# A change to a kernel

A Trainium2 kernel in raw Bass. Each change is traced through the code before it is run; then its result is given, and at the end why.

## The inputs

From the reference program:

~~~python
D_MODEL = 1024
BATCH = 1
SEQ = 2048
DEPTH = 1
HEAD_DIM = 64
MIX_WIDTH = D_MODEL
A_WIDTH = MIX_WIDTH // 4
A_HEADS = A_WIDTH // HEAD_DIM
CHUNK = 128
B_WIDTH = MIX_WIDTH // 2
B_HEADS = B_WIDTH // HEAD_DIM
B_KV_HEADS = B_HEADS // 4
KV_WIDTH = B_KV_HEADS * HEAD_DIM
WINDOW = 128
BLOCK = WINDOW
N_BUCKETS = 32
MAX_DISTANCE = 128
C_WIDTH = MIX_WIDTH - A_WIDTH - B_WIDTH
CONV_WIDTH = 31
IN_WIDTH = 2 * A_WIDTH + B_WIDTH + 2 * KV_WIDTH + 2 * C_WIDTH
N_EXPERTS = 32
N_GROUPS = 4
EXPERTS_PER_GROUP = N_EXPERTS // N_GROUPS
TOP_K = 2
D_EXPERT = D_MODEL // 2
MOE_BLOCK = 128
ALPHA = (2 * DEPTH) ** 0.25
BETA = (8 * DEPTH) ** -0.25
LN_EPS = 1e-5
ADA_SCALE = 0.2
NEG_INF = -1e30
kernel_name = 'hybrid_gmlp_swa_conformer_grouped_moe_encoder'
_drawn_inputs = setup_inputs
def setup_inputs(seed: int = 0) -> dict:
    key = jax.random.key(seed)
    ks = iter(jax.random.split(key, 40))
    def nrm(shape, s=1.0):
        return s * jax.random.normal(next(ks), shape, jnp.float32)
    L = DEPTH
    return {
        'x': nrm((BATCH, SEQ, D_MODEL)),
        'c': nrm((BATCH, D_MODEL)),
        'ada_w': nrm((L, D_MODEL, 6 * D_MODEL), ADA_SCALE * D_MODEL ** -0.5),
        'ada_b': nrm((L, 6 * D_MODEL), 0.02),
        'w_in': nrm((L, D_MODEL, IN_WIDTH), D_MODEL ** -0.5),
        'b_in': nrm((L, IN_WIDTH), 0.02),
        'gmlp_ln_g': 1.0 + nrm((L, A_WIDTH), 0.02),
        'gmlp_ln_b': nrm((L, A_WIDTH), 0.02),
        'gmlp_ws': nrm((L, A_HEADS, CHUNK, CHUNK), CHUNK ** -0.5),
        'gmlp_bs': 1.0 + nrm((L, A_HEADS, CHUNK), 0.02),
        'attn_sink': nrm((L, B_HEADS), 0.5),
        'conv_w': nrm((L, CONV_WIDTH, C_WIDTH), CONV_WIDTH ** -0.5),
        'conv_b': nrm((L, C_WIDTH), 0.02),
        'conv_ln_g': 1.0 + nrm((L, C_WIDTH), 0.02),
        'conv_ln_b': nrm((L, C_WIDTH), 0.02),
        'w_out': nrm((L, MIX_WIDTH, D_MODEL), BETA * MIX_WIDTH ** -0.5),
        'b_out': nrm((L, D_MODEL), 0.02),
        'ln_mix_g': 1.0 + nrm((L, D_MODEL), 0.02),
        'ln_mix_b': nrm((L, D_MODEL), 0.02),
        'w_gate': nrm((L, N_EXPERTS, D_MODEL, D_EXPERT), D_MODEL ** -0.5),
        'w_up': nrm((L, N_EXPERTS, D_MODEL, D_EXPERT), D_MODEL ** -0.5),
        'w_down': nrm((L, N_EXPERTS, D_EXPERT, D_MODEL), BETA * D_EXPERT ** -0.5),
        'ln_ffn_g': 1.0 + nrm((L, D_MODEL), 0.02),
        'ln_ffn_b': nrm((L, D_MODEL), 0.02),
        'rel_bias': nrm((N_BUCKETS, B_HEADS), 0.5),
        'router_w': nrm((D_MODEL, N_EXPERTS), D_MODEL ** -0.5),
        'router_bias': nrm((N_EXPERTS,), 0.01),
    }
def setup_inputs(seed=0):
    import zlib
    import numpy as np
    out = dict(_drawn_inputs(seed))
    spreads = {}
    factors = {'gmlp_ln_g': 3.631,
     'gmlp_ln_b': 4.599,
     'gmlp_bs': 3.406,
     'attn_sink': 8.0,
     'conv_ln_g': 3.731,
     'conv_ln_b': 6.593,
     'ln_ffn_g': 2.827,
     'ln_ffn_b': 2.91}
    for name, (base, spread) in spreads.items():
        noise = np.random.default_rng([zlib.crc32(name.encode()), seed]).standard_normal(out[name].shape)
        drawn = base * np.exp(spread * noise) if base else spread * noise
        out[name] = __import__('jax').numpy.asarray(drawn.astype(out[name].dtype))
    for name, factor in factors.items():
        out[name] = (out[name] * factor).astype(out[name].dtype)
    return out
~~~

## The kernel

This version passes the check below. Parts that the changes do not touch are left out, as marked.

~~~python
import math
from contextlib import ExitStack
import numpy as np
import concourse.bass as bass
from concourse import mybir
ALU = mybir.AluOpType
ACT = mybir.ActivationFunctionType
AX = mybir.AxisListType
F32 = mybir.dt.float32
F32R = mybir.dt.float32r
I32 = mybir.dt.int32
P = 128
D = 1024
SEQ = 2048
TILES = SEQ // P
DC = D // P
HD = 64
A_W, A_HEADS = 256, 4
B_W, B_HEADS, KV_HEADS = 512, 8, 2
C_W, TAPS = 256, 31
HALO = TAPS // 2
CC = C_W // P
# ... lines 23 to 29 left out
N_BUCKETS, MAX_DISTANCE = 32, 128
# ... lines 31 to 36 left out
HALF = 512
ROWS = 32
# ... lines 39 to 50 left out
GU_SLOTS, DOWN_SLOTS = 3, 2
GU_BY_ACT, GU_BY_DVE = (1, 3, 5, 7), (0, 2, 4, 6)
# ... lines 53 to 59 stand in the diff
                  ("group_tie", GROUPS * GROUPS), ("e_plus_1", E), ("e_from_32", E), ("block_starts", SLOTS - 1),
                  ("minus_half", 1), ("masked", 1), ("list_column", 2), ("gu_slot_steps", E), ("eps", 1),
# ... lines 62 to 100 left out
    half, exact = N_BUCKETS // 2, N_BUCKETS // 4
# ... lines 102 to 114 left out
    def one(self):
        self.n += 1
        return 1
# ... lines 118 to 126 left out
    if any(not isinstance(value, int) for _, value in waits):
        engine.wait_ge(*met)
    for sem, value in waits:
# ... lines 130 to 132 left out
GATE, VALUE, SGU_V, SGU_U, KEY, VAL, QUERY = range(7)
CHUNK_KINDS = ((GATE, VALUE), (GATE, VALUE), (SGU_V, SGU_V), (SGU_U, SGU_U), (KEY, VAL), (QUERY, QUERY),
               (QUERY, QUERY))
CHUNK_PAIRS = len(CHUNK_KINDS)
CHUNKS = 2 * CHUNK_PAIRS
PER_HALF = 4 * CHUNK_PAIRS
UNITS = 2 * PER_HALF
MACROS = SEQ // HALF
QPAIRS = B_HEADS // 2
EDGE = 32
SPAN = SEQ // 2
CONV_FIRST = (0, SPAN - EDGE // 2)
CONV_COUNT = (SPAN - EDGE // 2, SPAN + EDGE // 2)
LN_WINDOWS = (((0, 512), (512, 496)), ((0, 352), (352, 344), (696, 344)))
# ... lines 147 to 153 stand in the diff
    h, r = divmod(n, PER_HALF)
    return h, r // 4, r % 4 // 2, r % 2
# ... lines 156 to 161 stand in the diff
EMPTIED_BY_DVE = (VALUE, KEY, QUERY)
QUERY_CHUNKS = slice(2 * 5, 2 * 7)
MINUS_SCALE = -HD ** -0.5
def project_tokens(nc, io, keep):
    with ExitStack() as ctx:
        def sb(name, shape, dt=F32):
            return ctx.enter_context(nc.sbuf_tensor(name, shape, dt))
        def sem(name):
            keep["done_semaphores"].append(nc.alloc_semaphore(name=name))
            return keep["done_semaphores"][-1]
        const = keep["const"]
        C = {k: const[:, a:b] for k, (a, b) in CONST.items()}
        ident = C["identity"]
        k_all, v_all, carry = keep["k_all"], keep["v_all"], keep["carry"]
        x_raw = keep["x_raw"]
        x_hi = [sb(f"x_hi_{m}", [P, DC, HALF], F32R) for m in range(2)]
        x_lo = [sb(f"x_lo_{m}", [P, DC, HALF], F32R) for m in range(2)]
        w_raw = [sb(f"w_raw_{i}", [P, DC, P]) for i in range(2)]
        w_hi = [sb(f"w_hi_{i}", [P, DC, P], F32R) for i in range(2)]
        w_lo = [sb(f"w_lo_{i}", [P, DC, P], F32R) for i in range(2)]
        sig = sb("sig", [P, 2, HALF])
        y_win = sb("y_win", [P, CC, EDGE + SPAN + EDGE // 2])
        conv = sb("conv", [P, CC, SPAN + EDGE // 2])
        gelu_v, gelu_u = sb("gelu_v", [P, 2, HALF]), sb("gelu_u", [P, 2, HALF])
# ... lines 186 to 189 left out
        tmp = sb("sgu_tmp", [P, 2, HALF])
        std = sb("conv_std", [P, SPAN + EDGE // 2])
        v_stat = sb("v_stat", [P, 4, 6])
        v_mean = sb("v_mean", [P, 4, 2])
        v_var, v_rstd = sb("v_var", [P, 4]), sb("v_rstd", [P, 4])
# ... lines 195 to 201 stand in the diff
        g_bs = sb("g_bs_rows", [P, A_HEADS, P])
        g_gain = sb("g_gain", [P, 2])
        g_shift = sb("g_shift", [P, A_W])
        g_bias = sb("g_bias", [P, 2, P])
        cw = sb("cw", [P, CC, TAPS + 3])
# ... lines 207 to 213 stand in the diff
                    conv[:, :, :].rearrange("p a b -> p (a b)")[:, 0:2 * D]]
        wo_stage = [x[:, :, :].rearrange("p a b -> p (a b)") for x in (gelu_v, v_nat)]
        wo_stage_hi = gelu_u[:, :, :].rearrange("p a b -> p (a b)")
        gain1 = tmp[:, :, :].rearrange("p a b -> p (a b)")
        ada_late = [x_raw[:, 4 * i:4 * i + 4, :].rearrange("p a b -> p (a b)") for i in range(2)]
        banks = [ctx.enter_context(nc.psum_tensor(f"proj_bank{b}", [P, HALF], F32)) for b in range(8)]
# ... lines 220 to 227 stand in the diff
            sem("late_used"), sem("rows_read"), sem("rows_ready"), sem("rows_stored"))
        toe_filled, toe_ready, toe_stored, toe_spread = (
# ... lines 230 to 234 left out
        bias_filled, bias_ready = sem("bias_filled"), sem("bias_ready")
        x_landed = [sem(f"x_landed_{i}") for i in range(4)]
        x_mod_act, x_mod_dve, x_high, x_low = sem("x_mod_act"), sem("x_mod_dve"), sem("x_high"), sem("x_low")
        w_landed = [sem(f"w_landed_{i}") for i in range(2)]
        w_high, w_low = sem("w_high"), sem("w_low")
        filled, act_emptied, dve_emptied, kq_high = (
# ... lines 241 to 246 left out
        conv_steps, dve_steps = sem("conv_steps"), sem("dve_steps")
# ... lines 248 to 250 left out
        cat_high, cat_low = sem("cat_high"), sem("cat_low")
        cat_stored = [sem(f"cat_stored_{i}") for i in range(2)]
# ... lines 253 to 258 stand in the diff
            h, m = divmod(macro, 2)
            return h * (4 + 2 * len(LN_WINDOWS[0])) + 2 * m + c
# ... lines 261 to 275 left out
        def _(sp):
            sp.dma_start(ada_c[:, :], io["c"]).then_inc(consts_landed, 16)
            sp.dma_start(const[:, :], io["const"]).then_inc(consts_landed, 16)
# ... lines 279 to 288 stand in the diff
                    sp.wait_ge(w_low, c - 1)
                sp.dma_start(w_raw[side][:, :, :].rearrange("p a b -> p (a b)"), io["w_in"][2 * p + side]
                             ).then_inc(w_landed[side], 16)
            def load_x(macro, piece):
                sp.dma_start(x_raw[:, 2 * piece:2 * piece + 2, :].rearrange("p a b -> p (a b)"),
                             io["xT"][macro, :, 2 * HALF * piece:2 * HALF * (piece + 1)]
# ... lines 295 to 301 stand in the diff
            def store_cat(index, dst):
                sp.wait_ge(cat_low, index + 1)
                for hl in range(2):
                    sp.dma_start(dst(hl), cat_stage[:, index % 2, hl, 0:dst(hl).shape[-1]] if len(dst(hl).shape) == 2
                                 else cat_stage[:, index % 2, hl, :].rearrange("p (t c) -> p t c", c=P)
                                 ).then_inc(cat_stored[index % 2], 16)
# ... lines 308 to 322 left out
            def store_q(n):
                h, p, m, side = unit_of(n)
                at = units_up_to(n, (QUERY,)) - 1
                sp.wait_ge(dve_emptied, units_up_to(n, EMPTIED_BY_DVE))
                for hl in range(2):
# ... lines 328 to 340 stand in the diff
                h, p, m, side = unit_of(n)
# ... lines 342 to 357 stand in the diff
                if h == 0 and r == 20:
# ... lines 359 to 365 stand in the diff
                if h == 0 and r == 27:
                    for piece in range(4):
                        sp.wait_ge(x_low, 2 * DC + 2 * (piece + 1))
# ... lines 369 to 372 left out
                if h == 1 and r == 6:
                    sp.wait_ge(toe_spread, 16)
                    sp.wait_ge(x_low, DC * MACROS)
# ... lines 376 to 388 left out
            for slot in range(2):
                sp.wait_ge(cat_stored[slot], 16 * N_STAGED)
                sp.wait_ge(q_stored[slot], 16 * units_up_to(UNITS - 1, (QUERY,)))
            sp.wait_ge(yc_stored, 16 * len(late_cat))
            sp.wait_ge(rows_stored, 32)
# ... lines 394 to 417 stand in the diff
                    else:
                        pe.wait_ge(dve_emptied, units_up_to(n - 3, EMPTIED_BY_DVE))
                pe.wait_ge(w_low, chunk_of(h, p, side) + 1)
                for k in range(DC):
                    if p == 0 and side == 0:
                        pe.wait_ge(x_low, DC * macro + k + 1)
                    mm(bank[:, :], w_hi[side][:, k, :], x_hi[m][:, k, :], start=(k == 0), stop=False)
                    mm(bank[:, :], w_hi[side][:, k, :], x_lo[m][:, k, :], start=False, stop=False)
                    last = mm(bank[:, :], w_lo[side][:, k, :], x_hi[m][:, k, :], start=False, stop=(k == DC - 1))
                last.then_inc(filled, 1)
# ... lines 428 to 435 stand in the diff
                    last = mm(banks[ADA_BANK][32 * q:32 * q + 32, :], ada_silu[:, k:k + 1].to_broadcast([P, 32]),
                              ada_late[i % 2][:, q * HALF:(q + 1) * HALF], start=(k == 0), stop=(k == DC - 1))
                last.then_inc(late_used, 1)
            def transpose_sgu(macro):
                pe.wait_ge(act_emptied, units_up_to(PER_HALF * (macro // 2) + 9 + 2 * (macro % 2), EMPTIED_BY_ACT))
# ... lines 441 to 447 left out
                for i in range(4):
                    for c in range(2):
                        at = (i % 2) * A_W + c * P
                        last = tr(banks[V_BANKS[i // 2]][:, at:at + P], gelu_v[:, c, i * P:(i + 1) * P], ident)
                last.then_inc(vT_filled, 1)
            def mix(macro):
                pe.wait_ge(v_norm_ready, macro + 1)
                if macro > 0:
# ... lines 456 to 462 stand in the diff
                            head = 2 * c + hh
                            last = mm(banks[MIX_BANKS[c]][HD * hh:HD * hh + HD, i * P:(i + 1) * P],
                                      v_nat[:, i, head * HD:(head + 1) * HD], g_ws[:, head, :], start=True, stop=True)
                last.then_inc(mix_filled, 1)
            def transpose_val(macro):
                pe.wait_ge(act_emptied, units_up_to(PER_HALF * (macro // 2) + 17 + 2 * (macro % 2), EMPTIED_BY_ACT))
# ... lines 469 to 488 left out
            def conv_var(h):
                for w in range(len(LN_WINDOWS[h])):
                    n = LN_WINDOWS[h][w][1]
                    pe.wait_ge(sq_ready, windows_before(h, w) + 1)
                    for c in range(CC):
# ... lines 494 to 502 stand in the diff
                    transpose_sgu(2 * h)
# ... lines 504 to 517 left out
        def _(dve):
            tt, ts, stt, copy = (nc.vector.tensor_tensor, nc.vector.tensor_scalar, nc.vector.scalar_tensor_tensor,
                                 nc.vector.tensor_copy)
            steps = Count()
            steps.begin(0)
            def after():
                dve.wait_ge(dve_steps, steps.now())
            def low(out, raw, high):
                return tt(out, raw, high, ALU.subtract)
# ... lines 527 to 551 stand in the diff
                if CHUNK_KINDS[p][side] == QUERY:
                    stt(w_lo[side][:, :, :], w_raw[side][:, :, :], MINUS_SCALE, w_hi[side][:, :, :].bitcast(F32),
# ... lines 554 to 579 stand in the diff
                        done = CC * TAPS * h + TAPS * c + tap
# ... lines 581 to 586 stand in the diff
                        else:
                            dve.wait_ge(conv_steps, done)
                            stt(out, y_source(h, c, tap), cw[:, c, tap:tap + 1], out, ALU.mult, ALU.add
                                ).then_inc(conv_steps, 1)
                        yield tap
            def normalise_sgu(macro):
                dve.wait_ge(vT_filled, macro + 1)
                for i in range(4):
                    bank = banks[V_BANKS[i // 2]]
                    last = nc.vector.bn_stats(v_stat[:, i, :], bank[:, (i % 2) * A_W:(i % 2 + 1) * A_W])
                last.then_inc(dve_steps, steps.one())
# ... lines 598 to 655 left out
            def split_yc(h):
                for w in range(len(LN_WINDOWS[h])):
                    n = LN_WINDOWS[h][w][1]
                    for c in range(CC):
                        index = yc_index(h, w, c)
                        dve.wait_ge(cat_high, index + 1)
                        low(cat_stage[:, index % 2, 1, 0:n].bitcast(F32R), conv[:, c, conv_cols(h, w)],
                            cat_stage[:, index % 2, 0, 0:n]).then_inc(cat_low, 1)
            for h in range(2):
                taps = convolve(h)
# ... lines 666 to 672 stand in the diff
                    chunk = 2 * p + side
                    bias = b_in[:, chunk:chunk + 1]
                    if kind == VALUE:
                        if h == 1 and p == 0 and m == 0:
# ... lines 677 to 683 stand in the diff
                            ).then_inc(dve_emptied, 1)
                    elif kind == KEY:
# ... lines 686 to 695 left out
                    if WO_AT <= n < WO_AT + 2 * WO_ROWS:
                        k, low_part = divmod(n - WO_AT, 2)
                        if low_part:
                            dve.wait_ge(wo_high, k + 1)
                            stage = wo_stage[k % 2]
                            low(stage.bitcast(F32R), stage, wo_stage_hi).then_inc(wo_low, 1)
# ... lines 702 to 709 left out
                    if m == 1 and next_pair(h, p)[0] < 2:
                        split_w(*next_pair(h, p), side)
# ... lines 712 to 719 stand in the diff
                        dve.wait_ge(rows_read, part + 1)
                        rows = slice(0, P // 2) if part == 0 else slice(0, P)
# ... lines 722 to 745 left out
            split_late_yc(2)
# ... lines 747 to 760 stand in the diff
            def split_w(h, p, side):
# ... lines 762 to 791 stand in the diff
                act.wait_ge(val_filled, macro + 1)
                nc.scalar.copy(v_all[:, 4 * macro:4 * macro + 4, :].rearrange("p a b -> p (a b)"),
                               banks[VAL_BANK][:, :]).then_inc(val_emptied, 1)
            def high_ya(macro):
                for c in range(2):
                    index = ya_index(macro, c)
                    act.wait_ge(ya_ready, 2 * macro + c + 1)
                    if index >= 2:
                        act.wait_ge(cat_stored[index % 2], 32 * (index // 2))
                    nc.scalar.copy(cat_stage[:, index % 2, 0, :].bitcast(F32R), gelu_u[:, c, :]).then_inc(cat_high, 1)
# ... lines 802 to 805 left out
            def root(h):
                for w in range(len(LN_WINDOWS[h])):
                    act.wait_ge(var_filled, windows_before(h, w) + 1)
                    af(std[:, conv_cols(h, w)], banks[LN_BANKS[w]][:, 0:LN_WINDOWS[h][w][1]], ACT.Sqrt,
                       bias=C["eps"]).then_inc(std_ready, 1)
# ... lines 811 to 825 left out
            def late_silu(w):
                cols, n, at = conv_cols(1, w), LN_WINDOWS[1][w][1], windows_before(1, w)
                act.wait_ge(norm_ready, at + 1)
                for c in range(CC):
                    last = af(conv[:, c, cols], conv[:, c, cols], ACT.Silu, bias=cw[:, c, TAPS + 2:TAPS + 3],
                              scale=cw[:, c, TAPS + 1:TAPS + 2])
# ... lines 832 to 835 left out
                else:
                    act.wait_ge(vT_filled, MACROS)
                    act.wait_ge(cat_low, N_STAGED)
                    act.wait_ge(dve_emptied, units_up_to(PER_HALF + 7, EMPTIED_BY_DVE))
                act.wait_ge(silu_ready, at + 1)
# ... lines 841 to 843 left out
            for n in range(UNITS):
                h, p, m, side = unit_of(n)
                r = n % PER_HALF
                if n == UNITS - 2:
                    late_silu(0)
# ... lines 849 to 860 stand in the diff
                        act.wait_ge(vT_filled, macro)
# ... lines 862 to 889 stand in the diff
                    split_w(*next_pair(h, p), side)
                if WO_AT <= n < WO_AT + 2 * WO_ROWS and (n - WO_AT) % 2 == 0:
                    k = (n - WO_AT) // 2
                    act.wait_ge(wo_scaled, k + 1)
                    if k > 0:
# ... lines 895 to 902 stand in the diff
                    for k in range(DC):
                        split_x(2, k)
                if h == 0 and r == 27:
                    for k in range(DC):
                        modulate(3, k)
                        act.wait_ge(x_mod_act, BEFORE_X2 + DC + k + 1)
# ... lines 909 to 952 left out
        def sb(name, shape, dt=F32):
            return ctx.enter_context(nc.sbuf_tensor(name, shape, dt))
        def sem(name):
            return ctx.enter_context(nc.semaphore(name))
        const = keep["const"]
        C = {k: const[:, a:b] for k, (a, b) in CONST.items()}
        ident = C["identity"]
# ... lines 960 to 1009 left out
        S = [ctx.enter_context(nc.psum_tensor(f"psum_scores{g}", [P, HALF], F32)) for g in range(2)]
# ... lines 1011 to 1021 left out
        x_landed = [sem(f"x_tile_landed_{i}") for i in range(2)]
# ... lines 1023 to 1278 left out
            def low(out, raw, high):
                return tt(out, raw, high, ALU.subtract)
# ... lines 1281 to 1339 left out
            def modulate(t):
                dve.wait_ge(xn_ready, t + 1)
                if t > 0:
                    dve.wait_ge(h2_stored, 16 * t)
                    dve.wait_ge(h2T_filled, 2 * t)
                tt(h2[:, :], xn[:, :], h2_gain[:, :], ALU.mult).then_inc(h2_steps, 1)
                dve.wait_ge(h2_steps, t + 1)
                tt(h2[:, :], h2[:, :], h2_shift[:, :], ALU.add).then_inc(h2_ready, 1)
# ... lines 1348 to 1392 left out
                def after():
                    dve.wait_ge(router_steps, n.now())
# ... lines 1395 to 1501 left out
                def after():
                    dve.wait_ge(table_steps, made.now())
# ... lines 1504 to 1737 left out
        def sb(name, shape, dt=F32):
            return ctx.enter_context(nc.sbuf_tensor(name, shape, dt))
# ... lines 1740 to 1749 left out
        def sb(name, shape, dt=F32):
            return ctx.enter_context(nc.sbuf_tensor(name, shape, dt))
        def sem(name):
            return ctx.enter_context(nc.semaphore(name))
        const = keep["const"]
        C = {k: const[:, a:b] for k, (a, b) in CONST.items()}
        ident = C["identity"]
# ... lines 1757 to 1761 left out
        xT = sb("xT", [P, DC, ROWS])
# ... lines 1763 to 1803 left out
        def blocks(engine, but=0):
# ... lines 1805 to 2142 left out
def build(nc, io):
    with ExitStack() as ctx:
# ... lines 2145 to 2157 left out
        with ExitStack() as mixing:
            keep["k_all"] = mixing.enter_context(nc.sbuf_tensor("k_all", [P, 2, SEQ], F32R))
            keep["v_all"] = mixing.enter_context(nc.sbuf_tensor("v_all", [P, TILES, KV_W], F32))
            keep["x_raw"] = mixing.enter_context(nc.sbuf_tensor("x_raw", [P, DC, HALF], F32))
            keep["q_tile"] = mixing.enter_context(nc.sbuf_tensor("q_tile", [P, 2, QPAIRS, 2, P], F32R))
            keep["band_landed"] = mixing.enter_context(nc.semaphore("band_landed"))
            keep["q_landed"] = [mixing.enter_context(nc.semaphore(f"q_landed_{i}")) for i in range(2)]
# ... lines 2165 to 2167 left out
def kernel(**inputs):
# ... lines 2169 to 2195 left out
    arrays = {
        "const": const,
        "onehot": onehot,
# ... lines 2199 to 2206 stand in the diff
        "b_in": columns(a["b_in"][0][in_order]),
        "g_gain": columns(a["gmlp_ln_g"][0]),
# ... lines 2209 to 2228 left out
    io = {k: nc.dram_tensor(f"in_{k}", v.shape, mybir.dt.from_np(v.dtype), kind="ExternalInput").ap()
          for k, v in arrays.items()}
# ... lines 2231 to 2233 left out
    io["h2"] = nc.dram_tensor("h2_kept", (TILES + PAD_TILES, P, D), F32, kind="Internal").ap()
# ... lines 2235 to 2250 left out
~~~

## The check

Each version is built for the chip and then run in the instruction-level simulator with its race detector on. The run must end, and the outputs must be finite and agree with the reference within bounds. A version can fail by a data race, a semaphore race, a deadlock, NaN or inf, wrong values, a read of memory that it has not written, or a refusal by the build. The simulator fills memory that was never written with NaN and refuses most reads of bytes that still belong to an earlier tile.

## Change 1, to the kernel above

~~~diff
--- before.py
+++ after.py
@@ -53,7 +53,8 @@
 DOWN_BY_ACT, DOWN_BY_DVE = (1, 3), (0, 2)
 ADA_COLS = 6 * D // P
 ADA_PARTS, ADA_RING = 3, 4
-N_PARAMS = 7
+N_PARAMS = 6
+N_CONSTS = 6
 CONST = {}
 _at = 0
 for _name, _n in (("identity", P), ("ones", P), ("mean_c", P), ("earlier", P), ("expert_tie", E * EPG),
@@ -147,7 +148,10 @@
 LN_BANKS = (7, 4, 5)
 TAPS_AT = {4: 3, 5: 3, 6: 3, 7: 3, 8: 4, 9: 4, 10: 2, 11: 3, 12: 1, 13: 2, 14: 3, 15: 2, 16: 4, 17: 4, 18: 3, 19: 4,
            20: 3, 21: 4, 22: 4, 23: 3}
-ADA_AT = 2
+ADA_AT = 4
+MOD_BANKS = (5, 6)
+FIRST = (0, 2, 1, 3)
+ADA_AHEAD = 2
 WO_AT = 17
 WO_ROWS = DC + 1
 def unit_of(n):
@@ -156,6 +160,10 @@
 def kind_of(n):
     _, p, _, side = unit_of(n)
     return CHUNK_KINDS[p][side]
+def filled_by(n):
+    return FIRST.index(n) + 1 if n < len(FIRST) else n + 1
+def bank_of(n):
+    return 3 if n == 3 else n % 3
 def units_up_to(n, kinds):
     return sum(kind_of(i) in kinds for i in range(n + 1))
 EMPTIED_BY_ACT = (GATE, SGU_V, SGU_U, VAL)
@@ -195,7 +203,7 @@
         ada_c, ada_sig, ada_silu = sb("ada_c", [P, DC]), sb("ada_sig", [P, DC]), sb("ada_silu", [P, DC])
         ada_b = sb("ada_b_sb", [P, 2 * DC])
         ada_b_rows = sb("ada_b_rows", [P, 2, HALF])
-        mod, mod1 = sb("mod", [P, 2 * DC]), sb("mod1", [P, 2 * DC])
+        mod = sb("mod", [P, 2 * DC])
         mod_rows = sb("mod_rows", [P, 2, HALF])
         b_in = sb("b_in_cols", [P, CHUNKS])
         g_ws = sb("g_ws", [P, A_HEADS, P])
@@ -207,7 +215,8 @@
         relb = sb("relb", [N_BUCKETS + 1, B_HEADS])
         onehot = v_nat[0:N_BUCKETS + 1, 0:2, :].rearrange("p a b -> p (a b)")
         toe = v_nat[0:B_HEADS, 2:4, :].rearrange("p a b -> p (a b)")
-        ada_sum = [gelu_v[:, :, :].rearrange("p a b -> p (a b)"), gelu_u[:, :, :].rearrange("p a b -> p (a b)")]
+        ada_rows = gelu_v[:, 0, 0:2 * P]
+        x_next = [tmp[:, 0, :], tmp[:, 1, :], gelu_u[:, 0, :], gelu_u[:, 1, :]]
         ada_ring = [q_stage[:, :, :, :].rearrange("p a b c -> p (a b c)"),
                     cat_stage[:, :, :, :].rearrange("p a b c -> p (a b c)"),
                     y_win[:, :, :].rearrange("p a b -> p (a b)")[:, 0:2 * D],
@@ -220,8 +229,8 @@
         V_BANKS, MIX_BANKS, VAL_BANK, ADA_BANK = (3, 4), (5, 6), 3, 7
         consts_landed, params_landed = sem("consts_landed"), sem("params_landed")
         ada_landed = [sem(f"ada_landed_{i}") for i in range(ADA_RING)]
-        ada_used, ada_summed, mod_ready, mod1_ready = (
-            sem("ada_used"), sem("ada_summed"), sem("mod_ready"), sem("mod1_ready"))
+        ada_used, ada_copied, ada_summed, mod_ready = (
+            sem("ada_used"), sem("ada_copied"), sem("ada_summed"), sem("mod_ready"))
         ada_sig_ready, ada_silu_ready = sem("ada_sig_ready"), sem("ada_silu_ready")
         late_landed = [sem(f"ada_late_landed_{i}") for i in range(2)]
         late_used, rows_read, rows_ready, rows_stored = (
@@ -253,6 +262,10 @@
         q_bias_ready = sem("q_bias_ready")
         late_cat = [cat_stage[:, 0], cat_stage[:, 1], gelu_v, gelu_u, tmp, sig]
         late_cat_high, late_cat_low, yc_stored = sem("late_cat_high"), sem("late_cat_low"), sem("yc_stored")
+        def x_at(macro, k):
+            return 2 * k + macro + 1 if macro < 2 else DC * macro + k + 1
+        def raw_x(macro, k):
+            return x_next[k % 4] if macro == 1 else x_raw[:, k, :]
         def windows_before(h, w):
             return sum(len(LN_WINDOWS[i]) for i in range(h)) + w
         def ya_index(macro, c):
@@ -279,10 +292,16 @@
             sp.dma_start(ada_b[:, :], io["ada_b"]).then_inc(consts_landed, 16)
             sp.dma_start(relb[:, :], io["relb"]).then_inc(consts_landed, 16)
             sp.dma_start(onehot, io["onehot"]).then_inc(consts_landed, 16)
-            for k in range(DC):
+            def load_ada(k):
                 if k >= ADA_RING:
                     sp.wait_ge(ada_used, k - ADA_RING + 1)
                 sp.dma_start(ada_ring[k % ADA_RING], io["ada_w"][k]).then_inc(ada_landed[k % ADA_RING], 16)
+            def load_pair(k):
+                if k >= 4:
+                    sp.wait_ge(x_low, x_at(1, k - 4))
+                for macro in range(2):
+                    sp.dma_start(raw_x(macro, k), io["xT"][macro, :, HALF * k:HALF * (k + 1)]
+                                 ).then_inc(x_landed[k % 4], 16)
             def load_w(h, p, side):
                 c = chunk_of(h, p, side)
                 if c >= 2:
@@ -295,7 +314,7 @@
                              ).then_inc(x_landed[piece], 16)
             def load_late(i):
                 if i < 2:
-                    sp.wait_ge(x_low, DC + 4 * (i + 1))
+                    sp.wait_ge(x_low, x_at(0, 4 * i + 3))
                 else:
                     sp.wait_ge(late_used, i - 1)
                 sp.dma_start(ada_late[i % 2], io["ada_w"][DC + i]).then_inc(late_landed[i % 2], 16)
@@ -328,13 +347,20 @@
                     sp.dma_start(io["q"][8 * h + 4 * m:8 * h + 4 * m + 4, :, 2 * (p - 5) + side, hl, :].rearrange(
                         "t p n -> p t n"), q_stage[:, at % 2, hl, :].rearrange("p (t c) -> p t c", c=P)
                         ).then_inc(q_stored[at % 2], 16)
+            load_ada(0)
             load_w(0, 0, 0)
+            load_ada(1)
             load_w(0, 0, 1)
-            for piece in range(4):
-                load_x(0, piece)
-            for piece in range(4):
-                sp.wait_ge(x_low, 2 * (piece + 1))
-                load_x(1, piece)
+            for k in range(DC):
+                if k + ADA_AHEAD < DC:
+                    load_ada(k + ADA_AHEAD)
+                load_pair(k)
+            sp.dma_start(g_ws[:, :, :], io["g_ws"]).then_inc(params_landed, 16)
+            sp.dma_start(g_bs[:, :, :], io["g_bs"]).then_inc(params_landed, 16)
+            sp.dma_start(g_gain[:, :], io["g_gain"]).then_inc(params_landed, 16)
+            sp.dma_start(g_shift[:, :], io["g_shift"]).then_inc(params_landed, 16)
+            sp.dma_start(cw[:, :, :], io["cw"]).then_inc(params_landed, 16)
+            sp.dma_start(ada_b_rows[:, :, :], io["ada_b_rows"]).then_inc(params_landed, 16)
             sp.wait_ge(toe_ready, 1)
             sp.dma_start(io["toe_row"], toe).then_inc(toe_stored, 16)
             for n in range(UNITS):
@@ -342,16 +368,16 @@
                 r = n % PER_HALF
                 if m == 0 and next_pair(h, p)[0] < 2:
                     load_w(*next_pair(h, p), side)
-                if h == 0 and r < 2 * DC:
-                    load_late(r)
+                if h == 0 and ADA_AT - 2 <= r < ADA_AT - 2 + 2 * DC:
+                    load_late(r - ADA_AT + 2)
                 if n > 0 and kind_of(n - 1) == QUERY:
                     store_q(n - 1)
                 if r == 14:
                     store_ya(2 * h)
                 if r == 16:
                     store_ya(2 * h + 1)
-                if h == 0 and r in (11, 19):
-                    part = 0 if r == 11 else 1
+                if h == 0 and r in (13, 21):
+                    part = 0 if r == 13 else 1
                     sp.wait_ge(rows_ready, part + 1)
                     sp.dma_start(io["mods"][2 * part:2 * part + 2, :].rearrange("a (b n) -> (a b) n", n=HALF),
                                  mod_rows[0:P:32, part, :]).then_inc(rows_stored, 16)
@@ -359,7 +385,7 @@
                     sp.wait_ge(toe_stored, 16)
                     sp.dma_start(io["toe"].ap(), io["toe_row"].unsqueeze(1).to_broadcast([B_HEADS, P, 4 * P])
                                  ).then_inc(toe_spread, 16)
-                if h == 0 and r == 17:
+                if h == 0 and r == 19:
                     for piece in range(4):
                         sp.wait_ge(late_used, 2 * DC - 1 + piece // 2)
                         load_x(2, piece)
@@ -394,24 +420,56 @@
         @block.tensor
         def _(pe):
             mm, tr = nc.tensor.matmul, nc.tensor.transpose
-            pe.wait_ge(consts_landed, 16 * 5)
+            pe.wait_ge(consts_landed, 16 * N_CONSTS)
             mm(banks[4][0:B_HEADS, :], relb[:, :], onehot, start=True, stop=True).then_inc(toe_filled, 1)
-            pe.wait_ge(params_landed, 16 * N_PARAMS)
-            for c in range(2):
-                for hh in range(2):
-                    rows, head = slice(HD * hh, HD * hh + HD), 2 * c + hh
-                    out = banks[5][rows, c * P:(c + 1) * P]
-                    mm(out, g_shift[:, head * HD:(head + 1) * HD], g_ws[:, head, :], start=True, stop=False)
-                    last = mm(out, ident[:, 0:1].to_broadcast([P, HD]), g_bs[:, head, :], start=False, stop=True)
-            last.then_inc(bias_filled, 1)
-            pe.wait_ge(ada_used, DC)
-            for at in range(2 * DC):
-                last = mm(banks[6][:, at:at + 1], ada_sum[at // DC][:, (at % DC) * P:(at % DC + 1) * P],
-                          C["ones"][:, 0:1], start=True, stop=True)
-            last.then_inc(ada_summed, 1)
+            pe.wait_ge(ada_silu_ready, 1)
+            def sum_ada(k):
+                pe.wait_ge(ada_landed[k % ADA_RING], 16 * (k // ADA_RING + 1))
+                for j in range(DC):
+                    q = j % 4
+                    last = mm(banks[ADA_BANK][32 * q:32 * q + 32, 0:2 * P], ada_silu[:, j:j + 1].to_broadcast([P, 32]),
+                              ada_ring[k % ADA_RING][:, 2 * P * j:2 * P * (j + 1)], start=(j < 4), stop=(j >= 4))
+                last.then_inc(ada_used, 1)
+            def turn_ada(k):
+                pe.wait_ge(ada_copied, k + 1)
+                for part in range(2):
+                    last = mm(banks[MOD_BANKS[k % 2]][:, part:part + 1], ada_rows[:, part * P:(part + 1) * P],
+                              C["mean_c"][:, 0:1], start=True, stop=True)
+                last.then_inc(ada_summed, 1)
+            def project_first(k):
+                for n in (0, 1, 2, 3) if k < DC - 1 else FIRST:
+                    _, _, m, side = unit_of(n)
+                    bank = banks[bank_of(n)]
+                    if k == 0 and m == 0:
+                        pe.wait_ge(w_low, side + 1)
+                    if side == 0:
+                        pe.wait_ge(x_low, x_at(m, k))
+                    mm(bank[:, :], w_hi[side][:, k, :], x_hi[m][:, k, :], start=(k == 0), stop=False)
+                    mm(bank[:, :], w_hi[side][:, k, :], x_lo[m][:, k, :], start=False, stop=False)
+                    last = mm(bank[:, :], w_lo[side][:, k, :], x_hi[m][:, k, :], start=False, stop=(k == DC - 1))
+                    if k == DC - 1:
+                        last.then_inc(filled, 1)
+            for k in range(ADA_AHEAD):
+                sum_ada(k)
+                turn_ada(k)
+            for k in range(DC):
+                if k + ADA_AHEAD < DC:
+                    sum_ada(k + ADA_AHEAD)
+                project_first(k)
+                if k + ADA_AHEAD < DC:
+                    turn_ada(k + ADA_AHEAD)
+            def shift_bias():
+                pe.wait_ge(params_landed, 16 * N_PARAMS)
+                for c in range(2):
+                    for hh in range(2):
+                        rows, head = slice(HD * hh, HD * hh + HD), 2 * c + hh
+                        out = banks[5][rows, c * P:(c + 1) * P]
+                        mm(out, g_shift[:, head * HD:(head + 1) * HD], g_ws[:, head, :], start=True, stop=False)
+                        last = mm(out, ident[:, 0:1].to_broadcast([P, HD]), g_bs[:, head, :], start=False, stop=True)
+                last.then_inc(bias_filled, 1)
             def project(n):
                 h, p, m, side = unit_of(n)
-                macro, bank = 2 * h + m, banks[n % 3]
+                macro, bank = 2 * h + m, banks[bank_of(n)]
                 if n >= 3:
                     if kind_of(n - 3) in EMPTIED_BY_ACT:
                         pe.wait_ge(act_emptied, units_up_to(n - 3, EMPTIED_BY_ACT))
@@ -428,8 +486,6 @@
             def sum_late(i):
                 part, k = divmod(i, DC)
                 pe.wait_ge(late_landed[i % 2], 16 * (i // 2 + 1))
-                if i == 0:
-                    pe.wait_ge(ada_silu_ready, 1)
                 if i == DC:
                     pe.wait_ge(rows_read, 1)
                 for q in range(4):
@@ -456,7 +512,7 @@
                     pe.wait_ge(mix_emptied, 2 * macro)
                 else:
                     pe.wait_ge(bias_ready, 1)
-                    pe.wait_ge(mod_ready, 1)
+                    pe.wait_ge(mod_ready, DC)
                 for c in range(2):
                     for i in range(4):
                         for hh in range(2):
@@ -494,9 +550,11 @@
                         last = mm(banks[LN_BANKS[w]][:, 0:n], C["mean_c"], y_win[:, c, conv_cols(h, w)],
                                   start=(c == 0), stop=(c == CC - 1))
                     last.then_inc(var_filled, 1)
-            for n in range(UNITS):
+            for n in range(len(FIRST), UNITS):
                 project(n)
                 h, r = divmod(n, PER_HALF)
+                if n == 6:
+                    shift_bias()
                 if h == 0 and ADA_AT <= r < ADA_AT + 2 * DC:
                     sum_late(r - ADA_AT)
                 if r == 10:
@@ -527,25 +585,17 @@
             dve.wait_ge(ada_sig_ready, 1)
             tt(ada_silu[:, :], ada_c[:, :], ada_sig[:, :], ALU.mult).then_inc(ada_silu_ready, 1)
             dve.wait_ge(ada_silu_ready, 1)
-            for k in range(DC):
-                dve.wait_ge(ada_landed[k % ADA_RING], 16 * (k // ADA_RING + 1))
-                if k > 0:
-                    dve.wait_ge(ada_used, k)
-                for half in range(2):
-                    piece = ada_ring[k % ADA_RING][:, half * D:(half + 1) * D]
-                    if k == 0:
-                        last = ts(ada_sum[half], piece, ada_silu[:, 0:1], None, ALU.mult)
-                    else:
-                        last = stt(ada_sum[half], piece, ada_silu[:, k:k + 1], ada_sum[half], ALU.mult, ALU.add)
-                last.then_inc(ada_used, 1)
-            nc.vector.memset(y_win[:, :, 0:EDGE], 0.0).then_inc(dve_steps, steps.one())
-            nc.vector.memset(y_win[:, :, EDGE + SPAN:], 0.0).then_inc(dve_steps, steps.one())
+            dve.wait_ge(consts_landed, 16 * N_CONSTS)
+            ts(ada_b[:, DC:2 * DC], ada_b[:, DC:2 * DC], 1.0, None, ALU.add).then_inc(dve_steps, steps.one())
             nc.vector.memset(carry[:, :], 0.0).then_inc(dve_steps, steps.one())
-            dve.wait_ge(ada_summed, 1)
-            tt(mod[:, :], banks[6][:, 0:2 * DC], ada_b[:, :], ALU.add).then_inc(mod_ready, 1)
-            dve.wait_ge(mod_ready, 1)
-            ts(mod1[:, :], mod[:, :], 1.0, None, ALU.add).then_inc(mod1_ready, 1)
-            dve.wait_ge(mod1_ready, 1)
+            after()
+            def copy_ada(k):
+                dve.wait_ge(ada_used, k + 1)
+                copy(ada_rows, banks[ADA_BANK][:, 0:2 * P]).then_inc(ada_copied, 1)
+            def finish_mod(k):
+                dve.wait_ge(ada_summed, k + 1)
+                stt(mod[:, :].rearrange("p (s k) -> p s k", s=2)[:, :, k], banks[MOD_BANKS[k % 2]][:, 0:2], C_W / 32,
+                    ada_b[:, :].rearrange("p (s k) -> p s k", s=2)[:, :, k], ALU.mult, ALU.add).then_inc(mod_ready, 1)
             def split_w(h, p, side):
                 c = chunk_of(h, p, side)
                 dve.wait_ge(w_high, c + 1)
@@ -554,26 +604,31 @@
                         ALU.mult, ALU.subtract).then_inc(w_low, 1)
                 else:
                     low(w_lo[side][:, :, :], w_raw[side][:, :, :], w_hi[side][:, :, :].bitcast(F32)).then_inc(w_low, 1)
-            def modulate(macro, k):
-                dve.wait_ge(x_landed[k // 2], 16 * (macro + 1))
-                ts(x_raw[:, k, :], x_raw[:, k, :], mod1[:, DC + k:DC + k + 1], mod[:, k:k + 1], ALU.mult, ALU.add
+            def modulate_next(k):
+                dve.wait_ge(x_landed[k % 4], 32 * (k // 4 + 1))
+                dve.wait_ge(mod_ready, k + 1)
+                ts(raw_x(1, k), raw_x(1, k), mod[:, DC + k:DC + k + 1], mod[:, k:k + 1], ALU.mult, ALU.add
                    ).then_inc(x_mod_dve, 1)
             def split_x(macro, k):
-                dve.wait_ge(x_high, DC * macro + k + 1)
-                low(x_lo[macro % 2][:, k, :], x_raw[:, k, :], x_hi[macro % 2][:, k, :].bitcast(F32)
+                dve.wait_ge(x_high, x_at(macro, k))
+                low(x_lo[macro % 2][:, k, :], raw_x(macro, k), x_hi[macro % 2][:, k, :].bitcast(F32)
                     ).then_inc(x_low, 1)
-            def first_x(macro):
-                for k in range(1, DC, 2):
-                    modulate(macro, k)
-                    split_x(macro, k - 1)
-                    split_x(macro, k)
+            copy_ada(0)
+            finish_mod(0)
+            copy_ada(1)
             split_w(0, 0, 0)
-            first_x(0)
             split_w(0, 0, 1)
-            dve.wait_ge(bias_filled, 1)
-            copy(g_bias[:, :, :].rearrange("p a b -> p (a b)"), banks[5][:, 0:2 * P]).then_inc(bias_ready, 1)
-            first_x(1)
-            dve.wait_ge(params_landed, 16 * N_PARAMS)
+            for k in range(DC):
+                modulate_next(k)
+                split_x(0, k)
+                split_x(1, k)
+                if k + ADA_AHEAD < DC:
+                    copy_ada(k + ADA_AHEAD)
+                if k + 1 < DC:
+                    finish_mod(k + 1)
+            dve.wait_ge(ada_used, DC)
+            nc.vector.memset(y_win[:, :, 0:EDGE], 0.0).then_inc(dve_steps, steps.one())
+            nc.vector.memset(y_win[:, :, EDGE + SPAN:], 0.0).then_inc(dve_steps, steps.one())
             def convolve(h):
                 for c in range(CC):
                     for tap in range(TAPS):
@@ -581,6 +636,7 @@
                         out = conv[:, c, 0:CONV_COUNT[h]]
                         if tap == 0:
                             after()
+                            dve.wait_ge(params_landed, 16 * N_PARAMS)
                             dve.wait_ge(dve_emptied, units_up_to(PER_HALF * h + 4 * c + 3, EMPTIED_BY_DVE))
                             ts(out, y_source(h, c, 0), cw[:, c, 0:1], cw[:, c, TAPS:TAPS + 1], ALU.mult, ALU.add
                                ).then_inc(conv_steps, 1)
@@ -666,7 +722,7 @@
                 for r in range(PER_HALF):
                     n = PER_HALF * h + r
                     _, p, m, side = unit_of(n)
-                    macro, kind, bank = 2 * h + m, kind_of(n), banks[n % 3]
+                    macro, kind, bank = 2 * h + m, kind_of(n), banks[bank_of(n)]
                     if n == UNITS - 1:
                         split_late_yc(0)
                         split_late_yc(1)
@@ -677,7 +733,7 @@
                             dve.wait_ge(var_filled, len(LN_WINDOWS[0]))
                             copy(y_win[:, :, 0:EDGE], y_win[:, :, SPAN:SPAN + EDGE]).then_inc(dve_steps, steps.one())
                             after()
-                        dve.wait_ge(filled, n + 1)
+                        dve.wait_ge(filled, filled_by(n))
                         dve.wait_ge(act_emptied, units_up_to(n - 1, EMPTIED_BY_ACT))
                         at = EDGE + HALF * m
                         stt(y_win[:, p, at:at + HALF], bank[:, :], bias, sig[:, m, :], ALU.add, ALU.mult
@@ -712,8 +768,11 @@
                     if h == 1 and r == 0:
                         for k in range(DC):
                             split_x(3, k)
-                    if h == 0 and r in (9, 18):
-                        part = 0 if r == 9 else 1
+                    if n == 6:
+                        dve.wait_ge(bias_filled, 1)
+                        copy(g_bias[:, :, :].rearrange("p a b -> p (a b)"), banks[5][:, 0:2 * P]).then_inc(bias_ready, 1)
+                    if h == 0 and r in (11, 20):
+                        part = 0 if r == 11 else 1
                         dve.wait_ge(late_used, DC * (part + 1))
                         tt(mod_rows[:, part, :], banks[ADA_BANK][:, :], ada_b_rows[:, part, :], ALU.add
                            ).then_inc(rows_read, 1)
@@ -747,14 +806,8 @@
         @block.scalar
         def _(act):
             af = nc.scalar.activation
-            act.dma_start(b_in[:, :], io["b_in"]).then_inc(params_landed, 16)
-            act.dma_start(g_ws[:, :, :], io["g_ws"]).then_inc(params_landed, 16)
-            act.dma_start(g_bs[:, :, :], io["g_bs"]).then_inc(params_landed, 16)
-            act.dma_start(g_gain[:, :], io["g_gain"]).then_inc(params_landed, 16)
-            act.dma_start(g_shift[:, :], io["g_shift"]).then_inc(params_landed, 16)
-            act.dma_start(cw[:, :, :], io["cw"]).then_inc(params_landed, 16)
-            act.dma_start(ada_b_rows[:, :, :], io["ada_b_rows"]).then_inc(params_landed, 16)
-            act.wait_ge(consts_landed, 16 * 5)
+            act.dma_start(b_in[:, :], io["b_in"]).then_inc(consts_landed, 16)
+            act.wait_ge(consts_landed, 16 * N_CONSTS)
             af(ada_sig[:, :], ada_c[:, :], ACT.Sigmoid).then_inc(ada_sig_ready, 1)
             act.wait_ge(toe_filled, 1)
             nc.scalar.mul(toe, banks[4][0:B_HEADS, :], -1.0).then_inc(toe_ready, 1)
@@ -762,30 +815,28 @@
                 c = chunk_of(h, p, side)
                 act.wait_ge(w_landed[side], 16 * (c // 2 + 1))
                 if c >= 2:
-                    act.wait_ge(filled, PER_HALF * (c - 2 >= CHUNKS) + 4 * ((c - 2) % CHUNKS // 2) + 2 + side + 1)
+                    act.wait_ge(filled, filled_by(PER_HALF * (c - 2 >= CHUNKS) + 4 * ((c - 2) % CHUNKS // 2) + 2 + side))
                 if CHUNK_KINDS[p][side] == QUERY:
                     nc.scalar.mul(w_hi[side][:, :, :], w_raw[side][:, :, :], MINUS_SCALE).then_inc(w_high, 1)
                 else:
                     nc.scalar.copy(w_hi[side][:, :, :], w_raw[side][:, :, :]).then_inc(w_high, 1)
             def modulate(macro, k):
-                act.wait_ge(x_landed[k // 2], 16 * (macro + 1))
+                act.wait_ge(x_landed[k // 2], 64 + 16 * (macro - 1))
                 af(x_raw[:, k, :], x_raw[:, k, :], ACT.Identity, bias=mod[:, k:k + 1],
-                   scale=mod1[:, DC + k:DC + k + 1]).then_inc(x_mod_act, 1)
+                   scale=mod[:, DC + k:DC + k + 1]).then_inc(x_mod_act, 1)
             def split_x(macro, k):
-                nc.scalar.copy(x_hi[macro % 2][:, k, :], x_raw[:, k, :]).then_inc(x_high, 1)
-            def first_x(macro):
-                for k in range(0, DC, 2):
-                    modulate(macro, k)
-                    act.wait_ge(x_mod_act, DC // 2 * macro + k // 2 + 1)
-                    split_x(macro, k)
-                    act.wait_ge(x_mod_dve, DC // 2 * macro + k // 2 + 1)
-                    split_x(macro, k + 1)
+                nc.scalar.copy(x_hi[macro % 2][:, k, :], raw_x(macro, k)).then_inc(x_high, 1)
             split_w(0, 0, 0)
             split_w(0, 0, 1)
-            act.wait_ge(mod1_ready, 1)
-            first_x(0)
-            first_x(1)
-            act.wait_ge(params_landed, 16 * N_PARAMS)
+            for k in range(DC):
+                act.wait_ge(mod_ready, k + 1)
+                act.wait_ge(x_landed[k % 4], 32 * (k // 4 + 1))
+                af(x_raw[:, k, :], x_raw[:, k, :], ACT.Identity, bias=mod[:, k:k + 1],
+                   scale=mod[:, DC + k:DC + k + 1]).then_inc(x_mod_act, 1)
+                act.wait_ge(x_mod_act, k + 1)
+                split_x(0, k)
+                act.wait_ge(x_mod_dve, k + 1)
+                split_x(1, k)
             nc.scalar.mul(b_in[:, QUERY_CHUNKS], b_in[:, QUERY_CHUNKS], MINUS_SCALE).then_inc(q_bias_ready, 1)
             BEFORE_X2 = DC
             def keep_val(macro):
@@ -849,12 +900,12 @@
                 if n == UNITS - 1:
                     late_silu(1)
                     late_silu(2)
-                kind, bank, macro = kind_of(n), banks[n % 3], 2 * h + m
+                kind, bank, macro = kind_of(n), banks[bank_of(n)], 2 * h + m
                 bias = b_in[:, 2 * p + side:2 * p + side + 1]
                 if kind == GATE:
                     if n >= 4:
                         act.wait_ge(dve_emptied, units_up_to(n - 3 if p == 1 else n - PER_HALF + 5, EMPTIED_BY_DVE))
-                    act.wait_ge(filled, n + 1)
+                    act.wait_ge(filled, filled_by(n))
                     af(sig[:, m, :], bank[:, :], ACT.Sigmoid, bias=bias).then_inc(act_emptied, 1)
                 elif kind == SGU_V:
                     if macro > 0:
@@ -862,28 +913,28 @@
                     if macro == 2:
                         act.wait_ge(wo_hi_stored, 16 * WO_ROWS)
                         act.wait_ge(wo_lo_stored[0], 16 * (WO_ROWS - WO_ROWS // 2))
-                    act.wait_ge(filled, n + 1)
+                    act.wait_ge(filled, filled_by(n))
                     af(gelu_v[:, side, :], bank[:, :], ACT.Gelu_apprx_tanh, bias=bias).then_inc(act_emptied, 1)
                 elif kind == SGU_U:
                     if macro > 0:
                         act.wait_ge(cat_low, ya_index(macro - 1, side) + 1)
-                    act.wait_ge(filled, n + 1)
+                    act.wait_ge(filled, filled_by(n))
                     af(gelu_u[:, side, :], bank[:, :], ACT.Gelu_apprx_tanh, bias=bias).then_inc(act_emptied, 1)
                 elif kind == KEY:
-                    act.wait_ge(filled, n + 1)
+                    act.wait_ge(filled, filled_by(n))
                     af(k_all[:, 0, HALF * macro:HALF * (macro + 1)], bank[:, :], ACT.Identity, bias=bias
                        ).then_inc(kq_high, 1)
                 elif kind == VAL:
                     if macro > 0:
                         act.wait_ge(val_filled, macro)
-                    act.wait_ge(filled, n + 1)
+                    act.wait_ge(filled, filled_by(n))
                     af(val_T[:, :], bank[:, :], ACT.Identity, bias=bias).then_inc(act_emptied, 1)
                 elif kind == QUERY:
                     act.wait_ge(q_bias_ready, 1)
                     at = units_up_to(n, (QUERY,)) - 1
                     if at >= 2:
                         act.wait_ge(q_stored[at % 2], 32 * (at // 2))
-                    act.wait_ge(filled, n + 1)
+                    act.wait_ge(filled, filled_by(n))
                     af(q_stage[:, at % 2, 0, :].bitcast(F32R), bank[:, :], ACT.Identity, bias=bias
                        ).then_inc(kq_high, 1)
                 if m == 1 and next_pair(h, p)[0] < 2:
@@ -895,8 +946,8 @@
                         act.wait_ge(wo_hi_stored, 16 * k)
                     nc.scalar.copy(wo_stage_hi.bitcast(F32R) if k < DC else wo_stage_hi, wo_stage[k % 2]
                                    ).then_inc(wo_high, 1)
-                if h == 0 and r in (20, 21):
-                    for k in range(DC // 2 * (r - 20), DC // 2 * (r - 19)):
+                if h == 0 and r in (22, 23):
+                    for k in range(DC // 2 * (r - 22), DC // 2 * (r - 21)):
                         modulate(2, k)
                 if h == 0 and r == 25:
                     act.wait_ge(x_mod_act, BEFORE_X2 + DC)
@@ -2199,8 +2250,9 @@
         "x": x.reshape(TILES, P, D),
         "xT": x.reshape(MACROS, HALF, DC, P).transpose(0, 3, 2, 1).reshape(MACROS, P, DC * HALF),
         "c": a["c"].reshape(DC, P).T,
-        "ada_w": a["ada_w"][0].reshape(DC, P, ADA_PARTS, 2 * D).transpose(2, 0, 1, 3).reshape(
-            ADA_PARTS * DC, P, 2 * D),
+        "ada_w": np.concatenate([
+            a["ada_w"][0][:, 0:2 * D].reshape(DC, P, 2, DC, P).transpose(3, 1, 0, 2, 4).reshape(DC, P, 2 * D),
+            a["ada_w"][0][:, 2 * D:].reshape(DC, P, ADA_PARTS - 1, 2 * D).transpose(2, 0, 1, 3).reshape(-1, P, 2 * D)]),
         "ada_b": a["ada_b"].reshape(ADA_COLS, P).T[:, 0:2 * DC],
         "ada_b_rows": np.broadcast_to(late_b.transpose(1, 0, 2)[:, None], (4, P // 4, 2, HALF)).reshape(P, 2, HALF),
         "w_in": a["w_in"][0][:, in_order].reshape(DC, P, CHUNKS, P).transpose(2, 1, 0, 3).reshape(CHUNKS, P, DC * P),
~~~

### Trace

1. The diff, hunk by hunk.
- Constants: `N_PARAMS` 7 to 6, `N_CONSTS = 6`, `ADA_AT` 2 to 4, `MOD_BANKS = (5, 6)`, `FIRST`, `ADA_AHEAD`.
- `filled_by`, `bank_of`: unit 3 moves to bank 3, and the first four units complete in the order 0, 2, 1, 3.
- Buffers: `mod1` goes; `ada_rows` lies in `gelu_v`, `x_next` in `tmp` and `gelu_u`.
- Semaphores: `ada_copied` in, `mod1_ready` out; `x_at`, `raw_x` are new.
- SP: ada ring and x pairs interleaved, six params moved here, late loads and row stores two units later.
- PE: `sum_ada`, `turn_ada`, `project_first`, `shift_bias` at n == 6.
- DVE: `copy_ada`, `finish_mod`, `modulate_next`; memsets of `y_win` moved; g_bias copy at n == 6; rows at 11 and 20.
- ACT: `b_in` counts on `consts_landed`; new first loop; `filled_by`; modulate(2) at 22, 23.
- Host: the first third of `ada_w` is permuted.

2. Arithmetic of the modulation. Host: `reshape(DC, P, 2, DC, P)` is (j, p, s, k, q), and `transpose(3, 1, 0, 2, 4)` gives (k, p, j, s, q). So ring piece k at columns 256j to 256j+255 holds shift then scale for output chunk k and input chunk j, matching `2 * P * j:2 * P * (j + 1)`. In `sum_ada` quadrant q gets j = q with start and j = q + 4 without; the Trainium skill's PSUM page confines a start's clearing to the written quadrants, so four groups in bank 7 coexist. Each quadrant's 32 rows are equal. `turn_ada` sums 128 rows against `mean_c`, used by `conv_var` as a mean over 256 channels, hence 1/256: the result is 32/256 of the sum, and `C_W / 32` = 8 restores it. `ada_b[:, DC:]` gains 1.0 first, then `after()` waits, so `mod[:, DC + k]` is 1 + scale, what `mod1` was. The definition line of `mean_c` is left out; its use fixes the value.

3. Is `stt` in `finish_mod` legal? The output and in1 are [P, 2] with step 8 in SBUF, in0 is PSUM columns 0:2: one PSUM input, same partitions. Legal.

4. Can bank 7 or `ada_rows` be overwritten while in use? PE order is sum 0, turn 0, sum 1, turn 1, then per k: sum k+2, project k, turn k+2. sum 1 follows `pe.wait_ge(ada_copied, 1)`, so the copy of bank 7 is done. copy 2 waits `ada_used` 3, from sum 2, issued after turn 1 on PE; the Trainium skill's TensorE page says matmuls complete in program order, so turn 1 has finished reading `ada_rows`. At k = 5, the last copy (7) waits 8 in the same way. Closed.

5. Banks 5 and 6: turn 2 rewrites bank 5 after `ada_copied` 3. copy 2 sits in DVE trip 0 after `modulate_next(0)`, which waits `mod_ready` 1, so finish 0 has completed. For turn 7, copy 7 is in trip 5, after `mod_ready` 6, so finish 5 is done. `shift_bias` into bank 5 follows project 7, whose x_low 15 follows finish 6. Bank 6 in `mix` has `pe.wait_ge(mod_ready, DC)`. Closed.

6. Could ACT read `mod` while `finish_mod(k + 1)` writes it? Columns differ, and even by range the write follows `split_x(1, k)`, which waits x_high 2k+2, after ACT's modulate of k. Ordered.

7. The x counts. DVE and ACT both do (0,k), (1,k): values 2k+1 and 2k+2, as `x_at` says; macro 2 starts at 17. x_landed[0]: pair 0 gives 32, pair 4 brings 64, issued only after x_low 2, when both waits for 32 have passed. Macros 2 and 3 wait 80 and 96, from `64 + 16 * (macro - 1)`. `x_next[k % 4]` is refilled after `x_at(1, k - 4)`, so both readers are done. `x_mod_act` is 8 after the loop, equal to `BEFORE_X2 = DC`.

8. Does the start-up deadlock? SP trip 2 loads ada 4 after `ada_used` 1; trip 4 loads ada 6 after 3, then pair 4 after x_low 2. PE's project 0 needs w_low 2 and x_low 2; DVE supplies these after copy 1, which needs only sums 0 and 1. ACT's first splits need `toe_filled`, PE's first matmul. In trip k, copy k+2 needs sum k+2, which stands before project k and after turn k+1, needing only copy k+1. finish k+1 needs turn k+1, after project k-1. Last: trip 7 does neither copy nor finish. It progresses.

9. First units. `filled` is incremented at k = 7 in order 0, 2, 1, 3, and waits are 1, 3, 2, 4 for n = 0 to 3. ACT splits chunk 2 into w_hi[0] at `filled_by(2)` = 2: units 0 and 2, side 0's readers, are both finished. Chunk 3 waits 4. project(6) reuses bank 0, last used by unit 0, but waits for unit 3's emptying by DVE. Is unit 0 covered? DVE's unit 3 waits `act_emptied` for units up to 2, so yes. The same wait frees bank 3 before `transpose_sgu`.

10. Params. SP sends g_ws, g_bs, g_gain, g_shift, cw, ada_b_rows: six. consts: ada_c, const, ada_b, relb, onehot and b_in: six, and every printed wait takes 96. DVE waits for params at tap 0, drawn at r = 4 by TAPS_AT, before g_bias (n = 6) and rows (r = 11). PE waits in `shift_bias`. ACT has lost its own wait; its printed cw reader `late_silu` follows `norm_ready` from DVE. Closed.

11. Aliases. The ring slots y_win, conv, q_stage and cat_stage are read by PE now. The y_win memsets follow `dve.wait_ge(ada_used, DC)`; conv's first write is later on DVE, and ACT's stage writes follow `filled`, raised after sum 7. gelu_v is first rewritten at n = 8, gelu_u at 12, both after all x_low. The load of `gain1` into tmp is in left-out lines; it needs the late rows, so it cannot come before the start-up is over.

12. The late shift. load_late runs at r = 2 to 17, sum_late at 4 to 19. DVE r = 11 waits late_used 8 (sum 7 at r = 11); sum 8 at 12 waits rows_read 1. DVE r = 20 waits 16, from r = 19. SP stores at 13 and 21, after these. load_x(2) at SP r = 19 waits 15 and 16; PE's r ≤ 19 needs weights that SP issued by r = 17. Does bank 7 meet LN_BANKS? TAPS_AT sums to 62 at r = 23, after the row read at 20. ACT's modulate at 22 and 23 follows load_x at 19. The left-out lines around `rows_stored` cannot be checked.

13. Weighing: no printed fault. The riskiest access is the single `ada_rows` rewritten by `copy_ada(k + 2)` while turns read it; `dve.wait_ge(ada_used, k + 1)` with PE's in-order completion closes it. What remains is left-out code tied to the moved late units. The forecast is a pass.

Verdict before the run: it passes the check (chance of passing: 84 in 100).

### Result

The version passed the check. It also gave the right result on a Trainium2 chip.

## Why change 1 passed

A near version failed with a data race:

~~~text
PsumBankConflict: PSUM bank conflict (core 0): PE WRITE(proj_bank6) and the earlier DVE READ(proj_bank6) both use PSUM bank 6, partitions 0-31, and nothing orders them: the earlier instruction is DVE instruction #13 and engine PE is only synchronized with DVE instructions through #12.
[cut]
~~~

From that version to this one:

~~~diff
--- before.py
+++ after.py
@@ -150,4 +150,5 @@
            20: 3, 21: 4, 22: 4, 23: 3}
 ADA_AT = 4
+MOD_BANKS = (5, 6)
 FIRST = (0, 2, 1, 3)
 ADA_AHEAD = 2
@@ -433,5 +434,5 @@
                 pe.wait_ge(ada_copied, k + 1)
                 for part in range(2):
-                    last = mm(banks[6][:, 2 * k + part:2 * k + part + 1], ada_rows[:, part * P:(part + 1) * P],
+                    last = mm(banks[MOD_BANKS[k % 2]][:, part:part + 1], ada_rows[:, part * P:(part + 1) * P],
                               C["mean_c"][:, 0:1], start=True, stop=True)
                 last.then_inc(ada_summed, 1)
@@ -594,5 +595,5 @@
             def finish_mod(k):
                 dve.wait_ge(ada_summed, k + 1)
-                stt(mod[:, :].rearrange("p (s k) -> p s k", s=2)[:, :, k], banks[6][:, 2 * k:2 * k + 2], C_W / 32,
+                stt(mod[:, :].rearrange("p (s k) -> p s k", s=2)[:, :, k], banks[MOD_BANKS[k % 2]][:, 0:2], C_W / 32,
                     ada_b[:, :].rearrange("p (s k) -> p s k", s=2)[:, :, k], ALU.mult, ALU.add).then_inc(mod_ready, 1)
             def split_w(h, p, side):
~~~

The narrowest place is the handoff between `turn_ada` on PE and `finish_mod` on DVE. `pe.wait_ge(ada_copied, k + 1)` orders `turn_ada(k)` behind DVE's instructions only through `copy_ada(k)`. In the loop, DVE issues `copy_ada(k + 2)` before `finish_mod(k + 1)`, so that wait does not cover the read of the preceding chunk.

The near version kept every chunk in `banks[6]`, at separate columns. Its message reports a PE write beside a DVE read, #13, with PE synchronized only through #12. Counting the printed DVE instructions from the `ada_silu` one makes #12 `copy_ada(2)` and #13 `finish_mod(1)`; the pair is therefore likely `turn_ada(2)` against `finish_mod(1)`.

`banks[MOD_BANKS[k % 2]]` now puts turn 2 in bank 5 while finish 1 reads bank 6. Turn 3 returns to bank 6 after copy 3, which follows `modulate_next(1)` and its `dve.wait_ge(mod_ready, k + 1)`: finish 1 is complete.

The deciding rule is in the message and in the Trainium skill's PSUM page: disjoint columns do not separate two engines in one bank and quadrant. That page says such a collision gives an error and wrong data on trn2; no chip run of the near version is shown.

The trace in hindsight. Step 5 decided it: "turn 2 rewrites bank 5 after `ada_copied` 3", with finish 0 complete through `mod_ready` 1, and finish 5 complete before turn 7. Step 13 ranked `ada_rows` as the riskiest access; the near run broke at the bank pair that step 5 closes.

Step 2 inferred `mean_c` from its use in `conv_var`. Steps 10, 11 and 12 leaned partly on left-out lines: unseen readers of the parameters, the load of `gain1`, and the lines around `rows_stored`. The pass shows no fault there in the simulated run, and the chip run gave the right result.

To carry over. When PE fills a PSUM bank again and again while DVE drains it, check that PE's wait covers the drain of that bank's previous contents, not only an earlier DVE copy; separate columns do not help, while alternating banks works if the later wait covers the drain from two steps before.
